# A change to a kernel

A Trainium2 kernel in Tile for eight cores. Each change is traced through the code before it is run; then its result is given, and at the end why.

## The inputs

From the reference program:

~~~python
D_MODEL = 1024
BATCH = 1
SEQ = 256
DEPTH = 2
N_MIXERS = 2
N_HEADS = 8
HEAD_DIM = D_MODEL // N_HEADS
ATTN_WIDTH = N_HEADS * HEAD_DIM
BLOCK = 256
TOPK_BLOCKS = 3
QUERY_CHUNK = 32
CONV_WIDTH = 3
D_FF = int(math.ceil((8 * D_MODEL / 3) / 256) * 256)
N_ATTN_LAYERS = (DEPTH + 1) // 2
N_CONV_LAYERS = DEPTH // 2
EPS = 1e-6
kernel_name = "hybrid_moba_shortconv_adaln"
_drawn_inputs = setup_float32
def setup_float32(seed: int = 0) -> dict:
    key = jax.random.key(0)
    ks = jax.random.split(key, 16)
    f32 = jnp.float32
    nrm = lambda k, shape, s: (jax.random.normal(k, shape, f32) * s)
    return {
        "x": nrm(ks[0], (BATCH, SEQ, D_MODEL), 1.0),
        "c": nrm(ks[1], (BATCH, D_MODEL), 1.0),
        "w_ada": nrm(ks[2], (DEPTH, D_MODEL, 6 * D_MODEL), 0.5 * D_MODEL ** -0.5),
        "b_ada": nrm(ks[3], (DEPTH, 6 * D_MODEL), 0.02),
        "norm_mix": 1.0 + nrm(ks[4], (DEPTH, D_MODEL), 0.02),
        "norm_ffn": 1.0 + nrm(ks[5], (DEPTH, D_MODEL), 0.02),
        "w_qkv": nrm(ks[6], (N_ATTN_LAYERS, D_MODEL, 3 * ATTN_WIDTH), D_MODEL ** -0.5),
        "w_o": nrm(ks[7], (N_ATTN_LAYERS, ATTN_WIDTH, D_MODEL), ATTN_WIDTH ** -0.5),
        "q_gain": 1.0 + nrm(ks[8], (N_ATTN_LAYERS, HEAD_DIM), 0.02),
        "k_gain": 1.0 + nrm(ks[9], (N_ATTN_LAYERS, HEAD_DIM), 0.02),
        "w_in": nrm(ks[10], (N_CONV_LAYERS, D_MODEL, 3 * D_MODEL), D_MODEL ** -0.5),
        "conv_w": nrm(ks[11], (N_CONV_LAYERS, CONV_WIDTH, D_MODEL), CONV_WIDTH ** -0.5),
        "w_out": nrm(ks[12], (N_CONV_LAYERS, D_MODEL, D_MODEL), D_MODEL ** -0.5),
        "w_gate_up": nrm(ks[13], (DEPTH, D_MODEL, 2 * D_FF), D_MODEL ** -0.5),
        "w_down": nrm(ks[14], (DEPTH, D_FF, D_MODEL), D_FF ** -0.5),
    }
def setup_float32(seed=0):
    import zlib
    import numpy as np
    out = dict(_drawn_inputs(seed))
    spreads = {}
    factors = {'norm_mix': 4.619, 'norm_ffn': 6.491, 'q_gain': 8.0, 'k_gain': 8.0}
    for name, (base, spread) in spreads.items():
        noise = np.random.default_rng([zlib.crc32(name.encode()), seed]).standard_normal(out[name].shape)
        drawn = base * np.exp(spread * noise) if base else spread * noise
        out[name] = __import__('jax').numpy.asarray(drawn.astype(out[name].dtype))
    for name, factor in factors.items():
        out[name] = (out[name] * factor).astype(out[name].dtype)
    return out
def setup_inputs():
    return {k: jnp.asarray(v).astype(jnp.bfloat16) for k, v in setup_float32(0).items()}
~~~

## The kernel

This version passes the check below. Lines that stand in the diff are not repeated here, as marked.

~~~python
from concourse import bass, mybir
ALL = ("core_a", "core_b", "hbm")
BF = mybir.dt.bfloat16
F32 = mybir.dt.float32
AF = mybir.ActivationFunctionType
OP = mybir.AluOpType
# ... lines 7 to 13 stand in the diff
def input_shard_spec():
    return {
        "c": (None, ALL),
        "w_ada": (None, ALL, None),
        "w_o": (None, None, ALL),
        "w_out": (None, None, ALL),
        "w_down": (None, ALL, None),
        "conv_w": (None, None, ALL),
    }
def kernel(tc, ins, outs):
    nc = tc.nc
    out = outs[0]
    with (
        tc.sbuf_pool(name="w", bufs=1) as wp,
        tc.sbuf_pool(name="a", bufs=1) as ap,
        tc.sbuf_pool(name="t", bufs=3) as tp,
        tc.sbuf_pool(name="g", bufs=6) as gp,
        tc.psum_pool(name="psA", bufs=4) as psA,
        tc.psum_pool(name="psS", bufs=2) as psS,
        tc.psum_pool(name="psT", bufs=1) as psT,
        tc.psum_pool(name="psW", bufs=1) as psW,
        tc.manual_schedule(),
    ):
        V, S, T, G, Y = nc.vector, nc.scalar, nc.tensor, nc.gpsimd, nc.sync
        def bank():
            return psA.tile([128, 512], F32, name="mm")
        def small():
            return psS.tile([128, 512], F32, name="sm")
        cT = ap.tile([128, 1], BF, name="cT")
        wada = [wp.tile([128, 2048], BF, name=f"wada{i}") for i in range(6)]
        xt = [ap.tile([128, 1024], BF, name=f"xt{h}") for h in H]
        Y.dma_start(out=cT[:], in_=ins["c"].rearrange("o p -> p o"))
        S.dma_start(out=wada[0][:], in_=ins["w_ada"][0, :, 0:2048])
        for h in H:
            Y.dma_start(out=xt[h][:], in_=ins["x"][0, h * 128 : (h + 1) * 128, :])
        epst = ap.tile([128, 1], F32, name="epst")
        V.memset(epst[:], EPS)
        onb = ap.tile([128, 512], BF, name="onb")
        V.memset(onb[:], 1.0)
        onf = ap.tile([128, 128], F32, name="onf")
        V.memset(onf[:], 1.0)
        idf = ap.tile([128, 128], F32, name="idf")
        G.memset(idf[:], 0.0)
        G.affine_select(out=idf[:], in_=idf[:], compare_op=OP.not_equal, fill=1.0, base=0,
                        pattern=[[-1, 128]], channel_multiplier=1)
        negm = ap.tile([128, 128], BF, name="negm")
        G.memset(negm[:], 0.0)
        G.affine_select(out=negm[:], in_=negm[:], compare_op=OP.is_ge, fill=-1e30, base=0,
                        pattern=[[-1, 128]], channel_multiplier=1)
        idb = ap.tile([128, 128], BF, name="idb")
        V.tensor_copy(idb[:], idf[:])
        cu = ap.tile([128, 258], BF, name="cu")
        V.memset(cu[:, 0:2], 0.0)
        vpid = V.partition_id()
        tpid = T.partition_id()
        pw = psW.tile([128, 512], F32, name="warm")
        def warm(n):
            for _ in range(n):
                T.matmul(pw[:], lhsT=onb[:, 0:128], rhs=onb[:], start=True, stop=True)
        S.preload_act_table_set(LNEXP)
        prm = ap.tile([128, 128], BF, name="prm")
        prm2 = ap.tile([5, 128], BF, name="prm2")
        Y.dma_start(out=prm[0:96, :], in_=ins["b_ada"].rearrange("l (m f) -> (l m) f", f=128))
        Y.dma_start(out=prm[96:112, :], in_=ins["norm_mix"].rearrange("l (m f) -> (l m) f", f=128))
        Y.dma_start(out=prm[112:128, :], in_=ins["norm_ffn"].rearrange("l (m f) -> (l m) f", f=128))
        e = ap.tile([128, 1], F32, name="e")
        S.activation(e[:], cT[:], AF.Exp, scale=-1.0)
        pid = Y.partition_id()
        wq = [wp.tile([128, 8, 128], BF, name=f"wq{c}") for c in range(3)]
        wo = wp.tile([128, 8, 128], BF, name="wo")
        gu = [[wp.tile([128, 4, 352], BF, name=f"gu{l}_{i}") for i in range(4)] for l in range(2)]
        wd = [[wp.tile([FT[j], 1024], BF, name=f"wd{l}_{j}") for j in range(3)] for l in range(2)]
# ... lines 86 to 115 stand in the diff
        wis = [wiv[:, :, c, bass.ds(pid * 128, 128)] for c in range(3)]
        for kh in range(2):
            for c in (1, 0):
                load_cols(wq[c], wqs[c], (kh,))
        load(prm2[0:1, :], ins["q_gain"][:, :])
        load(prm2[1:2, :], ins["k_gain"][:, :])
        load(prm2[2:5, :], ins["conv_w"][0])
        load_cols(wq[2], wqs[2])
# ... lines 124 to 146 stand in the diff
        z_r = [ap.tile([128, 8, 128], BF, name=f"z_r{h}") for h in H]
        pd_s = [[ap.tile([128, 8, 128], BF, name=f"pd_s{i}_{h}") for h in H] for i in range(2)]
# ... lines 149 to 165 stand in the diff
                S.activation(ln[:, 0:n], src, AF.Ln, bias=epst[:])
                S.activation(dst, ln[:, 0:n], AF.Exp, scale=-0.5)
            V.tensor_scalar(e[:], e[:], 1.0, None, OP.add)
            V.reciprocal(e[:], e[:])
            scf = ap.tile([128, 1], F32, name="scf")
            V.tensor_mul(scf[:], cT[:], e[:])
            sc2 = ap.tile([128, 2], BF, name="sc2")
            V.tensor_copy(sc2[:, 0:1], scf[:])
            V.tensor_tensor(sc2[:, 1:2], scf[:], sc2[:, 0:1], OP.subtract)
            mods = ap.tile([128, 2, 6, 8], F32, name="mods")
            modsv = mods[:].rearrange("p l c k -> p (l c k)")
            prmT = ap.tile([128, 128], F32, name="prmT")
            prm2T = ap.tile([128, 5], F32, name="prm2T")
            def ada_mm(g):
                n = ada_n[g]
                ps = small()
                pv = ps[:, 0 : 2 * n].rearrange("p (m t) -> p m t", t=2)
                for m in range(n):
                    T.matmul(pv[:, m, :], lhsT=wada[ada_w[g][m // 16]][:, (m % 16) * 128 : (m % 16 + 1) * 128],
                             rhs=sc2[:], start=True, stop=True)
                return pv
            def ada_send(g, pv):
# ... lines 188 to 194 stand in the diff
            warm(4)
            ada_send(0, ada_mm(0))
            ms = ap.tile([128, 2], F32, name="ms")
            rt = ap.tile([128, 2], F32, name="rt")
            xTt = [ap.tile([128, 4, 256], BF, name=f"xT{i}") for i in range(2)]
            xT = [xTt[k // 4][:, k % 4, :] for k in range(8)]
            px = [psA.tile([128, 4, 256], BF, name="mm") for _ in range(2)]
            for h in H:
                for k in range(8):
                    T.transpose(px[k // 4][:, k % 4, h * 128 : (h + 1) * 128], xt[h][:, k * 128 : (k + 1) * 128], idb[:])
                junk = tp.tile([128, 1024], BF, name="junk")
                S.activation(junk[:], xt[h][:], AF.Square, scale=1.0 / 32, accum_out=ms[:, h : h + 1])
            V.tensor_copy(xTt[0][:], px[0][:])
            V.tensor_copy(xTt[1][:], px[1][:])
            pt = psT.tile([128, 1024], BF, name="tp")
            T.transpose(pt[:, 0:128], prm[:], idb[:])
            for h in H:
                T.transpose(pt[:, 256 + h * 128 : 384 + h * 128], xt[h][:, bass.ds(tpid * 128, 128)], idb[:])
            V.tensor_copy(prmT[:], pt[:, 0:128])
            warm(5)
            rsq(rt[:], ms[:])
            ada_recv(0)
            s0 = ap.tile([128, 8], F32, name="s0")
            V.scalar_tensor_tensor(s0[:], mods[:, 0, 1, :], 1.0, prmT[:, 96:104], OP.add, OP.mult)
            shb = ap.tile([128, 8, 2], BF, name="shb")
            V.tensor_copy(shb[:, :, 0], mods[:, 0, 0, :])
            V.tensor_tensor(shb[:, :, 1], mods[:, 0, 0, :], shb[:, :, 0], OP.subtract)
            dgs = []
            for h in H:
                dg = tp.tile([128, 128], F32, name="dg")
                V.tensor_scalar(dg[:], idf[:], rt[:, h : h + 1], None, OP.mult)
                dgs.append(dg)
            prb = small()
            for h in H:
                T.matmul(prb[:, h * 128 : (h + 1) * 128], lhsT=onf[:], rhs=dgs[h][:], start=True, stop=True)
            xh = ap.tile([128, 8, 256], BF, name="xh")
            xl = ap.tile([128, 8, 256], BF, name="xl")
            rb = ap.tile([128, 256], F32, name="rb0")
            gqk = ap.tile([128, 1], F32, name="gqk")
            gown = ap.tile([128, 4], F32, name="gown")
            pb = small()
            pbv = pb[:, 0:6].rearrange("p (c t) -> p c t", t=2)
            bq = ap.tile([128, 3], F32, name="bq")
            bqs = ap.tile([128, 2], F32, name="bqs")
            psq, psk = bank(), bank()
            for k in range(8):
                S.activation(xh[:, k, :], xT[k], AF.Copy, scale=s0[:, k : k + 1])
                V.scalar_tensor_tensor(xl[:, k, :], xT[k], s0[:, k : k + 1], xh[:, k, :], OP.mult, OP.subtract)
                if k == 0:
                    V.tensor_copy(rb[:], prb[:, 0:256])
                if k == 4:
                    V.tensor_copy(
                        gown[:], prmT[:, 96:128].rearrange("p (i k) -> p i k", k=8)[:, :, bass.ds(vpid, 1)].rearrange("p i k -> p (i k)"))
                for t, xx in enumerate((xh, xl)):
                    for c, ps in ((1, psk), (0, psq)):
                        T.matmul(ps[:, 0:256], lhsT=wq[c][:, k, :], rhs=xx[:, k, :],
                                 start=(k == 0 and t == 0), stop=(k == 7 and t == 1))
                if k == 5:
                    for c in range(2):
                        for j in range(8):
                            T.matmul(pbv[:, c, :], lhsT=wq[c][:, j, :], rhs=shb[:, j, :], start=(j == 0), stop=(j == 7))
                if k == 7:
                    V.tensor_reduce(bq[:, 0:2], pbv[:, 0:2, :], AX.X, OP.add)
                    V.tensor_scalar(bqs[:], bq[:, 0:2], 128.0 ** -0.5, None, OP.mult)
            T.transpose(pt[:, 128:133], prm2[:], idb[0:5, 0:5])
            psv = bank()
            def value(h):
                for k in range(8):
                    T.matmul(psv[:, h * 128 : (h + 1) * 128], lhsT=xh[:, k, h * 128 : (h + 1) * 128],
                             rhs=wq[2][:, k, :], start=(k == 0), stop=(k == 7))
            value(0)
            tq = ap.tile([128, 256], F32, name="tq")
            tk = ap.tile([128, 256], F32, name="tk")
            sqk = ap.tile([128, 256], BF, name="sqk")
            sqq = ap.tile([128, 256], BF, name="sqq")
            V.tensor_tensor(tk[:], psk[:, 0:256], rb[:], OP.mult)
            S.activation(sqk[:], tk[:], AF.Square, scale=128.0 ** -0.5, bias=bqs[:, 1:2])
            V.tensor_copy(prm2T[:], pt[:, 128:133])
            V.tensor_tensor(tq[:], psq[:, 0:256], rb[:], OP.mult)
            S.activation(sqq[:], tq[:], AF.Square, scale=128.0 ** -0.5, bias=bqs[:, 0:1])
            kn = ap.tile([128, 256], F32, name="kn")
            V.tensor_scalar(gqk[:], prm2T[:, 0:1], prm2T[:, 1:2], 128.0 ** -0.5, OP.mult, OP.mult)
            V.tensor_scalar(kn[:], tk[:], bq[:, 1:2], None, OP.add)
            qf = ap.tile([128, 256], F32, name="qf")
            V.tensor_scalar(qf[:], tq[:], bq[:, 0:1], gqk[:], OP.add, OP.mult)
            for k in range(8):
                T.matmul(pbv[:, 2, :], lhsT=wq[2][:, k, :], rhs=shb[:, k, :], start=(k == 0), stop=(k == 7))
            V.tensor_reduce(bq[:, 2:3], pbv[:, 2:3, :], AX.X, OP.add)
            pk = small()
            T.matmul(pk[:, 0:256], lhsT=onb[:, 0:128], rhs=sqk[:], start=True, stop=True)
            for h in H:
                T.matmul(pk[:, 256 + h : 257 + h], lhsT=sqq[:, h * 128 : (h + 1) * 128], rhs=onb[:, 0:1], start=True, stop=True)
            ss = []
            for h in H:
                n = 128 * (h + 1)
                s = bank()
                if h:
                    T.matmul(s[:, 0:128], lhsT=qf[:, 128:256], rhs=kn[:, 0:128], start=True, stop=True)
                T.matmul(s[:, n - 128 : n], lhsT=idb[:], rhs=negm[:], start=True, stop=False)
                T.matmul(s[:, n - 128 : n], lhsT=qf[:, h * 128 : (h + 1) * 128], rhs=kn[:, n - 128 : n], start=False, stop=True)
                ss.append(s)
            value(1)
            vt = ap.tile([128, 2, 128], BF, name="vt")
            rk = ap.tile([128, 258], F32, name="rk")
            lnk = ap.tile([128, 258], F32, name="lnk")
            S.activation(lnk[:], pk[:, 0:258], AF.Ln, bias=epst[:])
            S.activation(rk[:], lnk[:], AF.Exp, scale=-0.5)
            rq = rk[:, 256:258]
            mx = ap.tile([128, 2], F32, name="mx")
            nb = ap.tile([128, 2], F32, name="nb")
            rs = ap.tile([128, 2], F32, name="rs")
            P = ap.tile([128, 2, 256], BF, name="P")
            ada1 = ada_mm(1)
            sc = ap.tile([128, 2, 256], F32, name="sc")
            for h in H:
                n = 128 * (h + 1)
                V.tensor_tensor_reduce(out=sc[:, h, 0:n], in0=ss[h][:, 0:n], in1=rk[:, 0:n], scale=rq[:, h : h + 1], scalar=-3.0e38,
                                       op0=OP.mult, op1=OP.max, accum_out=mx[:, h : h + 1])
                V.tensor_scalar(nb[:, h : h + 1], mx[:, h : h + 1], -1.0, None, OP.mult)
                S.activation(P[:, h, 0:n], sc[:, h, 0:n], AF.Exp, bias=nb[:, h : h + 1], accum_out=rs[:, h : h + 1])
            for h in H:
                S.activation(vt[:, h, :], psv[:, h * 128 : (h + 1) * 128], AF.Copy, scale=rt[:, h : h + 1])
            xo = [[ap.tile([128, 128], F32, name=f"xo{i}_{h}") for h in H] for i in range(4)]
            for h in H:
                V.tensor_copy(xo[0][h][:], pt[:, 256 + h * 128 : 384 + h * 128])
            ada_send(1, ada1)
            pT = psT.tile([128, 1024], BF, name="tp")
            for h in H:
                n = 128 * (h + 1)
                V.reciprocal(rs[:, h : h + 1], rs[:, h : h + 1])
                V.tensor_scalar(P[:, h, 0:n], P[:, h, 0:n], rs[:, h : h + 1], None, OP.mult)
                PT = tp.tile([128, 2, 128], BF, name="PT")
                for j in range(h + 1):
                    T.transpose(pT[:, (h + j) * 128 : (h + j + 1) * 128], P[:, h, j * 128 : (j + 1) * 128], idb[:])
                V.tensor_copy(PT[:, 0 : h + 1, :], pT[:, h * 128 : h * 128 + n].rearrange("p (i t) -> p i t", t=128))
                po = bank()
# ... lines 331 to 368 stand in the diff
                r = ap.tile([128, 1, 128], F32, name=f"rb{i}_{h}")
                rsq(r[:, 0, :], ps[:, 0:128])
# ... lines 371 to 465 stand in the diff
                        ps = bank()
                        for s in range(4):
                            for j in range(3):
                                d = q * 4 + s
                                T.matmul(ps[:, s * 128 : (s + 1) * 128], lhsT=wd[l][j][:, d * 128 : (d + 1) * 128],
                                         rhs=f[0 : FT[j], j, :], start=(j == 0), stop=(j == 2))
                        pv = ps[:].rearrange("p (s t) -> p s t", s=4)
                        if q == 0:
# ... lines 474 to 542 stand in the diff
                V.tensor_copy(f_s[h][:], pf[h][:, 0:128])
                gather(f_r[h], f_s[h])
                Y.dma_start(out=out[0, h * 128 : (h + 1) * 128, :], in_=f_r[h][:].rearrange("p r f -> p (r f)"))
~~~

## The check

Each version is built for the chip and then run in the instruction-level simulator with its race detector on. The run must end, and the outputs must be finite and agree with the reference within bounds. A version can fail by a data race, a semaphore race, a deadlock, NaN or inf, wrong values, a read of memory that it has not written, or a refusal by the build. The simulator fills memory that was never written with NaN and refuses most reads of bytes that still belong to an earlier tile. Tile gives a tile its slot at its first write; tiles of one tag take their slots in the order in which the code first writes them, while other ready work may be reordered; a deadlock over slots is found when the kernel is built.

## Change 1, to the kernel above

~~~diff
--- before.py
+++ after.py
@@ -7,7 +7,6 @@
 AX = mybir.AxisListType
 EPS = 1e-6
 FT = (128, 128, 96)
-DEPTH = 5
 LNEXP = "natural_log_exp_and_others"
 SILU = "silu_and_others"
 H = range(2)
@@ -86,30 +85,29 @@
         win = [wp.tile([128, 8, 128], BF, name=f"win{c}") for c in range(3)]
         wou = wp.tile([128, 8, 128], BF, name="wou")
         flow = []
-        def load(dst, src, gate=None):
+        def load(dst, src, depth=5, gate=None):
             d = Y.dma_start(out=dst, in_=src)
             sync = mybir.DependencyInfo(mybir.DependencyClass.Sync, mybir.DependencyReason.DATA)
-            if len(flow) >= DEPTH:
-                tc.add_manual_dep(d.ins, flow[-DEPTH].ins.name, sync, reason="paced load")
+            if len(flow) >= depth:
+                tc.add_manual_dep(d.ins, flow[-depth].ins.name, sync, reason="paced load")
             if gate is not None:
                 tc.add_manual_dep(d.ins, gate.ins.name, sync, reason="load behind an exchange")
             flow.append(d)
-        def load_gu(l, gate=None):
+        def load_gu(l, kh, **kw):
             guv = ins["w_gate_up"][l].rearrange("(k p) (c f) -> p k c f", p=128, c=2)
-            for kh in range(2):
-                for c in range(2):
-                    load(gu[l][c * 2 + kh][:], guv[:, kh * 4 : kh * 4 + 4, c, bass.ds(pid * 352, 352)], gate)
-        def load_wd(l, gate=None):
+            for c in range(2):
+                load(gu[l][c * 2 + kh][:], guv[:, kh * 4 : kh * 4 + 4, c, bass.ds(pid * 352, 352)], **kw)
+        def load_wd(l, **kw):
             for j in range(3):
-                load(wd[l][j][:], ins["w_down"][l, j * 128 : j * 128 + FT[j], :], gate)
-        def load_cols(dst, src, halves=(0, 1), gate=None):
+                load(wd[l][j][:], ins["w_down"][l, j * 128 : j * 128 + FT[j], :], **kw)
+        def load_cols(dst, src, halves=(0, 1), **kw):
             for kh in halves:
-                load(dst[:, kh * 4 : kh * 4 + 4, :], src[:, kh * 4 : kh * 4 + 4, :], gate)
-        def load_ada(i):
+                load(dst[:, kh * 4 : kh * 4 + 4, :], src[:, kh * 4 : kh * 4 + 4, :], **kw)
+        def load_ada(i, **kw):
             l, q = divmod(i, 3)
             for p in range(2):
                 load(wada[i][:, p * 1024 : p * 1024 + 1024],
-                     ins["w_ada"][l, :, q * 2048 + p * 1024 : q * 2048 + p * 1024 + 1024])
+                     ins["w_ada"][l, :, q * 2048 + p * 1024 : q * 2048 + p * 1024 + 1024], **kw)
         wqv = ins["w_qkv"][0].rearrange("(k p) (c f) -> p k c f", p=128, c=3)
         wqs = [wqv[:, :, c, bass.ds(pid * 128, 128)] for c in range(3)]
         wiv = ins["w_in"][0].rearrange("(k p) (c f) -> p k c f", p=128, c=3)
@@ -124,23 +122,18 @@
         load_ada(1)
         load_ada(2)
         load_cols(wo, ins["w_o"][0].rearrange("(k p) f -> p k f", p=128))
-        load_gu(0)
-        load_wd(0)
-        load_ada(3)
-        load_ada(4)
-        load_ada(5)
-        def load_conv(gate):
-            for c in (1, 2, 0):
-                load_cols(win[c], wis[c], gate=gate)
-            load_cols(wou, ins["w_out"][0].rearrange("(k p) f -> p k f", p=128), gate=gate)
-        ada_n = (16, 32, 48)
-        ada_w = ((0,), (1, 2), (3, 4, 5))
+        load_gu(0, 0)
+        load_gu(0, 1, depth=4)
+        ada_b = (0, 16, 48, 64)
+        ada_n = (16, 32, 16, 32)
+        ada_w = ((0,), (1, 2), (3,), (4, 5))
         ada_s = [ap.tile([128, n], F32, name=f"adas{i}") for i, n in enumerate(ada_n)]
         ada_r = [ap.tile([128, 8, n], F32, name=f"adar{i}") for i, n in enumerate(ada_n)]
         o_s = [ap.tile([128, 128], BF, name=f"o_s{h}") for h in H]
         o_r = [ap.tile([128, 8, 128], BF, name=f"o_r{h}") for h in H]
         xs_s = [[ap.tile([128, 128], BF, name=f"xs_s{i}_{h}") for h in H] for i in range(3)]
-        xs_r = [[ap.tile([128, 8, 128], BF, name=f"xs_r{i}_{h}") for h in H] for i in range(3)]
+        xs_e = [[ap.tile([128, 8, 129 - h], BF, name=f"xs_r{i}_{h}") for h in H] for i in range(3)]
+        xs_r = [[t[:, :, 0:128] for t in p] for p in xs_e]
         sq_s = [[ap.tile([1, 128], F32, name=f"sq_s{i}_{h}") for h in H] for i in range(3)]
         sq_r = [[ap.tile([8, 128], F32, name=f"sq_r{i}_{h}") for h in H] for i in range(3)]
         z_s = [ap.tile([128, 128], BF, name=f"z_s{h}") for h in H]
@@ -149,17 +142,19 @@
         pd_r = [[ap.tile([128, 8, 128], BF, name=f"pd_r{i}_{h}") for h in H] for i in range(2)]
         f_s = [ap.tile([128, 128], BF, name=f"f_s{h}") for h in H]
         f_r = [ap.tile([128, 8, 128], BF, name=f"f_r{h}") for h in H]
-        shared = [*ada_r, *o_r, *sum(xs_r, []), *sum(sq_r, []), *z_r, *sum(pd_r, []), *f_r]
+        shared = [*ada_r, *o_r, *sum(xs_e, []), *sum(sq_r, []), *z_r, *sum(pd_r, []), *f_r]
         with tc.collective(
             replica_groups=[list(range(8))], shared_outs=[t[:] for t in shared], sems=len(shared)
         ) as cc:
             sems = {id(t): s for t, s in zip(shared, cc.sems)}
-            def bcast(dst, src, **kw):
-                s = sems[id(dst)]
-                inc = cc.remote_dma_broadcast_einops(dst[:], src[:], remote_sem=s, **kw)
-                cc.wait_inc(s, inc, acquire=[dst[:]])
-            def gather(dst, src):
-                bcast(dst, src, repeat="R p f -> S p R f")
+            def bcast(tile, src, **kw):
+                dst = tile[:, :, 0:128] if len(tile.shape) == 3 and tile.shape[2] == 129 else tile[:]
+                sem = sems[id(tile)]
+                inc = cc.remote_dma_broadcast_einops(dst, src[:], remote_sem=sem, **kw)
+                cc.wait_inc(sem, inc, acquire=[dst])
+                return cc.last_trigger
+            def gather(tile, src):
+                return bcast(tile, src, repeat="R p f -> S p R f")
             def rsq(dst, src):
                 n = src.shape[-1]
                 ln = tp.tile([128, 256], F32, name="ln")
@@ -188,7 +183,7 @@
                 V.tensor_reduce(ada_s[g][:], pv, AX.X, OP.add)
                 gather(ada_r[g], ada_s[g])
             def ada_recv(g):
-                b = (0, 16, 48)[g]
+                b = ada_b[g]
                 sl = modsv[:, b : b + ada_n[g]]
                 V.tensor_reduce(sl, ada_r[g][:].rearrange("p r m -> p m r"), AX.X, OP.add)
                 V.tensor_add(sl, sl, prmT[:, b : b + ada_n[g]])
@@ -331,38 +326,33 @@
                 for j in range(h + 1):
                     T.matmul(po[:, 0:128], lhsT=vt[:, j, :], rhs=PT[:, j, :], start=(j == 0), stop=(j == h))
                 S.activation(o_s[h][:], po[:, 0:128], AF.Identity, bias=bq[:, 2:3])
-                gather(o_r[h], o_s[h])
+                o_sent = gather(o_r[h], o_s[h])
+            load_wd(0, depth=3, gate=o_sent)
             own = ap.tile([128, 12], F32, name="own")
             so = ap.tile([128, 3], F32, name="so")
             gs = ap.tile([128, 3], F32, name="gs")
-            shx = [ap.tile([128, 8], BF, name=f"shx{i}") for i in range(3)]
             xsc = [[ap.tile([128, 128], F32, name=f"xsc{i}_{h}") for h in H] for i in range(3)]
-            def own_mods(l):
-                V.tensor_copy(own[:, l * 6 : l * 6 + 6], mods[:, l, :, bass.ds(vpid, 1)].rearrange("p c k -> p (c k)"))
+            def own_mods(l, lo, hi):
+                V.tensor_copy(own[:, l * 6 + lo : l * 6 + hi], mods[:, l, lo:hi, bass.ds(vpid, 1)].rearrange("p c k -> p (c k)"))
             def norm_prep(i, l, csh, gcol, gate):
                 V.scalar_tensor_tensor(so[:, i : i + 1], own[:, l * 6 + csh + 1 : l * 6 + csh + 2], 1.0,
                                        gown[:, gcol : gcol + 1], OP.add, OP.mult)
                 V.tensor_tensor(gs[:, i : i + 1], so[:, i : i + 1], own[:, gate : gate + 1], OP.mult)
-                V.tensor_copy(shx[i][:], mods[:, l, csh, :])
+                V.tensor_copy(xs_e[i][0][:, :, 128], mods[:, l, csh, :])
             def prescale(i, h):
                 V.tensor_scalar(xsc[i][h][:], xo[i][h][:], so[:, i : i + 1], None, OP.mult)
-            ada_recv(1)
-            own_mods(0)
-            norm_prep(0, 0, 3, 2, 2)
-            for h in H:
-                prescale(0, h)
             def update(i, h, ps, gate):
-                d = V.scalar_tensor_tensor(xs_s[i][h][:], ps, gs[:, i : i + 1], xsc[i][h][:], OP.mult, OP.add)
-                gather(xs_r[i][h], xs_s[i][h])
+                V.scalar_tensor_tensor(xs_s[i][h][:], ps, gs[:, i : i + 1], xsc[i][h][:], OP.mult, OP.add)
+                sent = gather(xs_e[i][h], xs_s[i][h])
                 V.scalar_tensor_tensor(xo[i + 1][h][:], ps, own[:, gate : gate + 1], xo[i][h][:], OP.mult, OP.add)
-                return d
+                return sent
             def rows(i, h):
                 sq = tp.tile([128, 128], BF, name="sq")
                 S.activation(sq[:], xo[i + 1][h][:], AF.Square, scale=1.0 / 32)
                 p1 = small()
                 T.matmul(p1[0:1, 0:128], lhsT=onb[:, 0:1], rhs=sq[:], start=True, stop=True)
                 S.copy(sq_s[i][h][:], p1[0:1, 0:128])
-                bcast(sq_r[i][h], sq_s[i][h], repeat="R p f -> S (R p) f")
+                return bcast(sq_r[i][h], sq_s[i][h], repeat="R p f -> S (R p) f")
             def norm_recv(i, h):
                 ps = small()
                 T.matmul(ps[:, 0:128], lhsT=onf[0:8, :], rhs=sq_r[i][h][:], start=True, stop=True)
@@ -371,95 +361,78 @@
                 return r
             def two(r, m=128):
                 return r[0:m].to_broadcast([m, 2, 128])
-            def biases(i, blocks):
-                n = len(blocks)
-                ps = small()
-                b = ap.tile([128, n], F32, name=f"bias{i}")
-                for j, w in enumerate(blocks):
-                    m = w[0].shape[-1]
-                    for k in range(8):
-                        T.matmul(ps[0:m, j : j + 1], lhsT=w[k], rhs=shx[i][:, k : k + 1], start=(k == 0), stop=(k == 7))
-                if n == 3:
-                    V.tensor_copy(b[:], ps[:, 0:3])
-                else:
-                    pv = ps[:, 0:6].rearrange("p (c j) -> p c j", c=2)
-                    bv = b[:].rearrange("p (c j) -> p c j", c=2)
-                    V.tensor_copy(bv[:, :, 0:2], pv[:, :, 0:2])
-                    V.tensor_copy(bv[0:96, :, 2], pv[0:96, :, 2])
-                return b
             def colpar(xr, w):
                 ps = bank()
                 for k in range(8):
                     T.matmul(ps[:, 0:128], lhsT=w[:, k, :], rhs=xr[:, k, :], start=(k == 0), stop=(k == 7))
                 return ps[:, 0:128]
-            def gu_blocks(l):
-                return [
-                    [gu[l][c * 2 + k // 4][:, k % 4, j * 128 : j * 128 + FT[j]] for k in range(8)]
-                    for c in range(2) for j in range(3)
-                ]
-            def ffn(i, l, src, w, gate_col, early, fill1, fill2):
-                blocks = gu_blocks(l)
-                update(i, 0, colpar(src[0], w), gate_col)
-                if early:
-                    rows(i, 0)
-                b = biases(i, blocks)
-                last = update(i, 1, colpar(src[1], w), gate_col)
-                if not early:
-                    rows(i, 0)
-                warm(3)
+            def pair(ps, n, m=128):
+                return ps[0:m, 0 : 2 * n].rearrange("p (c t) -> p c t", c=2)
+            def ffn(i, l, hook):
+                def blk(c, j, k):
+                    return gu[l][c * 2 + k // 4][:, k % 4, j * 128 : j * 128 + FT[j]]
+                b = ap.tile([128, 3, 2], F32, name=f"bias{i}")
                 fs = [ap.tile([128, 3, 128], BF, name=f"f{l}_{h}") for h in H]
-                tg = {}
-                def gate_up(h, j):
+                tg, sg = {}, {}
+                def scaled(h, j, ps, r):
+                    m, n = FT[j], 129 - h
+                    pv = pair(ps, n, m)
+                    if h == 0:
+                        V.tensor_copy(b[0:m, j, :], pv[:, :, 128])
+                    t = gp.tile([128, 2, 128], F32, name="tg")
+                    V.tensor_tensor(t[0:m], pv[:, :, 0:128], two(r, m), OP.mult)
+                    tg[h, j] = t
+                def gate(h, j):
                     m = FT[j]
+                    sg[h, j] = gp.tile([128, 128], F32, name="sg")
+                    S.activation(sg[h, j][0:m], tg[h, j][0:m, 0, :], AF.Silu, bias=b[0:m, j, 0:1])
+                def prod(h, j):
+                    m = FT[j]
+                    V.scalar_tensor_tensor(fs[h][0:m, j, :], tg[h, j][0:m, 1, :], b[0:m, j, 1:2], sg[h, j][0:m], OP.add, OP.mult)
+                def full(h, j):
                     ps = bank()
                     for c in range(2):
                         for k in range(8):
-                            T.matmul(ps[0:m, c * 128 : (c + 1) * 128], lhsT=blocks[c * 3 + j][k], rhs=xs_r[i][h][:, k, :],
+                            T.matmul(ps[0 : FT[j], c * 128 : (c + 1) * 128], lhsT=blk(c, j, k), rhs=xs_e[i][h][:, k, :],
                                      start=(k == 0), stop=(k == 7))
                     return ps
-                def scaled(h, j, ps, r):
-                    m = FT[j]
-                    t = gp.tile([128, 2, 128], F32, name="tg")
-                    V.tensor_tensor(t[0:m], ps[0:m, 0:256].rearrange("p (c t) -> p c t", c=2), two(r, m), OP.mult)
-                    tg[h, j] = t
-                def gate(h, j):
-                    m = FT[j]
-                    t = tg[h, j]
-                    sg = gp.tile([128, 128], F32, name="sg")
-                    S.activation(sg[0:m], t[0:m, 0, :], AF.Silu, bias=b[0:m, j : j + 1])
-                    return sg
-                def prod(h, j, sg):
-                    m = FT[j]
-                    V.scalar_tensor_tensor(fs[h][0:m, j, :], tg[h, j][0:m, 1, :], b[0:m, 3 + j : 4 + j], sg[0:m], OP.add, OP.mult)
-                p0 = gate_up(0, 0)
-                rows(i, 1)
+                pa = [bank() for _ in range(3)]
+                def half(kh, j):
+                    for c in range(2):
+                        for k in range(kh * 4, kh * 4 + 4):
+                            T.matmul(pa[j][0 : FT[j], c * 129 : (c + 1) * 129], lhsT=blk(c, j, k), rhs=xs_e[i][0][:, k, :],
+                                     start=(k == 0 and c == 0), stop=(k == 7), skip_group_check=True)
+                half(0, 0)
+                sent = rows(i, 1)
+                half(0, 1)
+                half(0, 2)
                 rA = norm_recv(i, 0)
-                p1 = gate_up(0, 1)
-                scaled(0, 0, p0, rA)
-                scaled(0, 1, p1, rA)
-                p2 = gate_up(0, 2)
+                half(1, 0)
+                scaled(0, 0, pa[0], rA)
+                half(1, 1)
+                scaled(0, 1, pa[1], rA)
                 rB = norm_recv(i, 1)
                 S.preload_act_table_set(SILU)
-                scaled(0, 2, p2, rA)
-                g00, g01, g02 = gate(0, 0), gate(0, 1), gate(0, 2)
-                fill1(last)
-                p0 = gate_up(1, 0)
-                scaled(1, 0, p0, rB)
-                prod(0, 0, g00)
-                prod(0, 1, g01)
-                g10 = gate(1, 0)
-                p1 = gate_up(1, 1)
-                prod(0, 2, g02)
-                scaled(1, 1, p1, rB)
-                g11 = gate(1, 1)
-                prod(1, 0, g10)
-                fill2()
-                p2 = gate_up(1, 2)
-                scaled(1, 2, p2, rB)
-                g12 = gate(1, 2)
-                prod(1, 1, g11)
-                prod(1, 2, g12)
-                S.preload_act_table_set(LNEXP)
+                half(1, 2)
+                scaled(0, 2, pa[2], rA)
+                for j in range(3):
+                    gate(0, j)
+                p = full(1, 0)
+                scaled(1, 0, p, rB)
+                gate(1, 0)
+                prod(0, 0)
+                prod(0, 1)
+                hook(0, sent)
+                p = full(1, 1)
+                scaled(1, 1, p, rB)
+                gate(1, 1)
+                prod(0, 2)
+                prod(1, 0)
+                p = full(1, 2)
+                scaled(1, 2, p, rB)
+                gate(1, 2)
+                prod(1, 1)
+                prod(1, 2)
                 for h in H:
                     f = fs[h]
                     for q in range(2):
@@ -474,69 +447,108 @@
                             S.copy(pd_s[l][h][:, 0:4, :], pv)
                         else:
                             V.tensor_copy(pd_s[l][h][:, 4:8, :], pv)
-                    bcast(pd_r[l][h], pd_s[l][h], rearrange="R p S f -> S p R f")
+                    sent = bcast(pd_r[l][h], pd_s[l][h], rearrange="R p S f -> S p R f")
+                    hook(1 + h, sent)
             dj = [ap.tile([128, 128], BF, name=f"dj{j}") for j in range(3)]
-            def prep1(gate):
-                load_conv(gate)
-                load_gu(1, gate)
-                ada_send(2, ada_mm(2))
-            def prep2():
-                ada_recv(2)
-                own_mods(1)
-                norm_prep(1, 1, 0, 1, 5)
-                norm_prep(2, 1, 3, 3, 8)
-                for h in H:
-                    prescale(1, h)
-                for j in range(3):
-                    V.tensor_scalar(dj[j][:], idf[:], prm2T[:, 2 + j : 3 + j], None, OP.mult)
-            ffn(0, 0, o_r, wo, 2, False, prep1, prep2)
-            warm(5)
+            ada_recv(1)
+            own_mods(0, 0, 6)
+            norm_prep(0, 0, 3, 2, 2)
+            for h in H:
+                prescale(0, h)
+            warm(2)
+            update(0, 0, colpar(o_r[0], wo), 2)
+            sent = update(0, 1, colpar(o_r[1], wo), 2)
+            rows(0, 0)
+            load_ada(3, depth=2, gate=sent)
+            for c in (1, 2, 0):
+                load_cols(win[c], wis[c], depth=3)
+            load_ada(4, depth=3)
+            warm(1)
+            def hook0(step, sent):
+                if step == 0:
+                    ada_send(2, ada_mm(2))
+                    for j in range(3):
+                        V.tensor_scalar(dj[j][:], idf[:], prm2T[:, 2 + j : 3 + j], None, OP.mult)
+                elif step == 1:
+                    ada_recv(2)
+                    own_mods(1, 0, 2)
+                    norm_prep(1, 1, 0, 1, 5)
+                else:
+                    S.preload_act_table_set(LNEXP)
+                    load_ada(5, depth=3, gate=sent)
+                    load_cols(wou, ins["w_out"][0].rearrange("(k p) f -> p k f", p=128), depth=3)
+                    for h in H:
+                        prescale(1, h)
+            ffn(0, 0, hook0)
+            warm(3)
             for h in H:
                 ps = bank()
                 for r in range(8):
                     T.matmul(ps[:, 0:128], lhsT=idb[:], rhs=pd_r[0][h][:, r, :], start=(r == 0), stop=(r == 7))
-                last = update(1, h, ps[:, 0:128], 5)
-            load_wd(1, last)
+                sent = update(1, h, ps[:, 0:128], 5)
+            load_gu(1, 0, depth=3, gate=sent)
             rows(1, 0)
             rows(1, 1)
-            warm(3)
-            cblk = [[win[c][:, k, :] for k in range(8)] for c in range(3)]
-            bb = biases(1, cblk)
-            for h in H:
-                prescale(2, h)
-            for h in H:
+            warm(1)
+            bb = ap.tile([128, 3], F32, name="bb")
+            pc, pcb, rbs = [], [], []
+            def conv_in(h, cols, n):
+                ps = bank()
+                for i, c in enumerate(cols):
+                    for k in range(8):
+                        T.matmul(ps[:, i * n : (i + 1) * n], lhsT=win[c][:, k, :], rhs=xs_e[1][h][:, k, :],
+                                 start=(k == 0), stop=(k == 7))
+                return ps
+            tcu = [tp.tile([128, 2, 128], F32, name="tcu") for _ in H]
+            t_u = [tp.tile([128, 128], F32, name="t_u") for _ in H]
+            t_b = [tp.tile([128, 128], F32, name="t_b") for _ in H]
+            def conv_mul(h):
+                n, o0 = 129 - h, h * 128
+                if h == 0:
+                    V.tensor_copy(bb[:, 1:3], pair(pc[h], n)[:, :, 128])
+                V.tensor_tensor(tcu[h][:], pair(pc[h], n)[:, :, 0:128], two(rbs[h]), OP.mult)
+                S.activation(t_u[h][:], tcu[h][:, 1, :], AF.Identity, bias=bb[:, 2:3])
+                if h == 0:
+                    V.tensor_copy(bb[:, 0:1], pcb[h][:, 128:129])
+                V.tensor_tensor(t_b[h][:], pcb[h][:, 0:128], rbs[h][:, 0, :], OP.mult)
+                V.scalar_tensor_tensor(cu[:, 2 + o0 : 130 + o0], tcu[h][:, 0, :], bb[:, 1:2], t_u[h][:], OP.add, OP.mult)
+            def conv_out(h):
                 o0 = h * 128
-                pc = bank()
-                for i, c in enumerate((1, 2)):
-                    for k in range(8):
-                        T.matmul(pc[:, i * 128 : (i + 1) * 128], lhsT=cblk[c][k], rhs=xs_r[1][h][:, k, :], start=(k == 0), stop=(k == 7))
-                if h == 0:
-                    rbs = [norm_recv(1, j) for j in H]
-                rb1 = rbs[h]
-                pcb = bank()
-                for k in range(8):
-                    T.matmul(pcb[:, 0:128], lhsT=cblk[0][k], rhs=xs_r[1][h][:, k, :], start=(k == 0), stop=(k == 7))
-                tcu = tp.tile([128, 2, 128], F32, name="tcu")
-                V.tensor_tensor(tcu[:], pc[:, 0:256].rearrange("p (c t) -> p c t", c=2), two(rb1), OP.mult)
-                t_u = tp.tile([128, 128], F32, name="t_u")
-                S.activation(t_u[:], tcu[:, 1, :], AF.Identity, bias=bb[:, 2:3])
-                t_b = tp.tile([128, 128], F32, name="t_b")
-                V.tensor_tensor(t_b[:], pcb[:, 0:128], rb1[:, 0, :], OP.mult)
-                V.scalar_tensor_tensor(cu[:, 2 + o0 : 130 + o0], tcu[:, 0, :], bb[:, 1:2], t_u[:], OP.add, OP.mult)
                 py = small()
                 for j in range(3):
                     T.matmul(py[:, 0:128], lhsT=dj[j][:], rhs=cu[:, j + o0 : j + 128 + o0], start=(j == 0), stop=(j == 2))
-                V.scalar_tensor_tensor(z_s[h][:], t_b[:], bb[:, 0:1], py[:, 0:128], OP.add, OP.mult)
-                gather(z_r[h], z_s[h])
+                V.scalar_tensor_tensor(z_s[h][:], t_b[h][:], bb[:, 0:1], py[:, 0:128], OP.add, OP.mult)
+                return gather(z_r[h], z_s[h])
+            pc.append(conv_in(0, (1, 2), 129))
+            rbs.append(norm_recv(1, 0))
+            pcb.append(conv_in(0, (0,), 129))
+            pc.append(conv_in(1, (1, 2), 128))
+            rbs.append(norm_recv(1, 1))
+            conv_mul(0)
+            conv_out(0)
+            pcb.append(conv_in(1, (0,), 128))
+            conv_mul(1)
+            sent = conv_out(1)
+            load_gu(1, 1, depth=3, gate=sent)
+            ada_send(3, ada_mm(3))
             dgg = ap.tile([128, 128], BF, name="dgg")
-            def prep3(gate):
-                V.tensor_scalar(dgg[:], idf[:], own[:, 11:12], None, OP.mult)
-            ffn(2, 1, z_r, wou, 8, True, prep3, lambda: None)
+            ada_recv(3)
+            own_mods(1, 2, 6)
+            norm_prep(2, 1, 3, 3, 8)
+            for h in H:
+                prescale(2, h)
+            V.tensor_scalar(dgg[:], idf[:], own[:, 11:12], None, OP.mult)
+            update(2, 0, colpar(z_r[0], wou), 8)
+            rows(2, 0)
+            sent = update(2, 1, colpar(z_r[1], wou), 8)
+            load_wd(1, depth=3, gate=sent)
+            warm(1)
+            ffn(2, 1, lambda step, sent: None)
             pf = []
             for h in H:
                 pf.append(bank())
                 T.matmul(pf[h][:, 0:128], lhsT=xo[3][h][:], rhs=idf[:], start=True, stop=False)
-            warm(4)
+            warm(2)
             for h in H:
                 for r in range(8):
                     T.matmul(pf[h][:, 0:128], lhsT=pd_r[1][h][:, r, :], rhs=dgg[:], start=False, stop=(r == 7))
~~~

### Trace

1. Hunks in diff order.
- `DEPTH` goes; `load` takes `depth=5, gate=None`; `load_gu` takes a half `kh`. Tiles `gu`, `wd`, `win`, `wada`, `wou` keep their shapes.
- The ada groups become four: `ada_b = (0, 16, 48, 64)`, `ada_n = (16, 32, 16, 32)`. One more shared tile and semaphore.
- `xs_e[i][0]` is `[128, 8, 129]`, `xs_e[i][1]` is `[128, 8, 128]`; `shx` goes; `bcast` clips the 129 tiles to 128 columns and returns `cc.last_trigger`.
- `biases` goes; column 128 carries the shift through the main matmuls. `ffn` splits the first half into `half(kh, j)` over three `mm` banks.
- The conv holds `pc`, `pcb`, `rbs` for both halves. `LNEXP` preload moves into `hook0`.

2. Loads. Every remaining call passes `gate` and `depth` by keyword, and `load_cols(wq[c], wqs[c], (kh,))` still binds `halves`. `flow[-depth]` always names an earlier load, so pacing adds no forward edge. Is `DEPTH` still read? Its only printed users were in `load`, which now says `depth`.

3. Can a gated load hold up what its own gate needs? Sync queue order after `load_gu(0, 1, depth=4)` is wd0, ada3, win, ada4, ada5, wou, gu1 half 0, gu1 half 1, wd1.
- wd0 waits on the second `o_r` trigger, which needs wq, wada0 and earlier work only.
- ada3 waits on the `update(0, 1)` trigger, which needs wo, `wada[1]` and `wada[2]`, all queued before wd0.
- ada5 waits on the second `pd_r[0]` trigger, which needs gu0, wd0 and, through `hook0` step 0, `wada[3]`: all earlier.
- gu1 half 0 waits on `update(1, 1)`, which needs only earlier loads. gu1 half 1 waits on `conv_out(1)`, which needs win. wd1 waits on `update(2, 1)`, which needs wou, `wada[4]` and `wada[5]`: all earlier.
No cycle forms. What object `cc.last_trigger` is lies in the library and is not printed; the code uses `gate.ins.name` on it.

4. Ada indices. `wada[i]` holds layer `i // 3`, two chunks of 1024. Group 2 has n = 16, so m = 0..15 reads `wada[3]`, layer 1 chunks 0 and 1, landing in `modsv[:, 48:64]`. Group 3 has m = 0..31: m = 15 reads `wada[4]`, m = 16 reads `wada[5]`, landing in 64:96, layer 1 chunks 2 to 5. The bias slice `prmT[:, 64:96]` ends where `norm_mix` starts. The totals of `ada_n` are 96 before and after, so bytes are unchanged.

5. Are the `own` columns written before use? `own_mods(0, 0, 6)` fills 0:6. At step 1, `own_mods(1, 0, 2)` fills 6:8; `norm_prep(1, 1, 0, 1, 5)` reads 7 and 5. Later `own_mods(1, 2, 6)` fills 8:12; `norm_prep(2, 1, 3, 3, 8)` reads 10 and 8, and `dgg` reads 11. `prescale(1, h)` reads `so[:, 1]` and `xo[1]`, both made. `prescale(2, h)` follows `update(1, h)`, which writes `xo[2]`.

6. Column 128. The writer is `V.tensor_copy(xs_e[i][0][:, :, 128], mods[:, l, csh, :])`: [128, 8] fp32 into bf16 with step 129, legal for VectorE in SBUF. For i = 0, 1 and 2 it stands before the code that sends or multiplies that tile. Reads are `xs_e[i][0][:, k, :]`, whose columns 0:128 come from the gather and 128 from this copy. No unwritten byte is read.

7. Can a peer's broadcast collide with that copy? For i = 2 a fast peer may send its `xs_s[2][0]` once it has all `z_r[0]` and all `ada_r[3]`, possibly before this core's `norm_prep(2, ...)`. The destination is `tile[:, :, 0:128]`: row R covers bytes 258R to 258R + 255, the copy writes bytes 258R + 256 and 257. The bytes are disjoint, so this order does not matter as far as the accesses are written. The Trainium skill's DMA page mentions read-modify-write on transfers under 512 B; it does not say that neighbouring bytes are rewritten. `acquire=[dst]` covers the bytes received, and `sems[id(tile)]` keys the full tile, which is in `shared`.

8. PSUM bits in `half`. For j = 0, `half(0, 0)` runs c = 0, k = 0 with start true, columns 0:129, then k = 1..3. Then c = 1, k = 0 has start false on columns 129:258. Does it add onto stale data? The Trainium skill's PSUM page says a first matmul clears the bits of the whole bank over the quadrants it writes, and a later matmul overwrites where the bit is clear. The c = 0 matmuls set columns 0:129 only, so c = 1 overwrites, and k = 1..3 add. `half(1, 0)` adds k = 4..7 to both. For j = 2, 96 partitions are three whole quadrants, the same for both c. Width 258 × 4 = 1032 bytes, inside one bank, and no other group shares it.

9. `full(1, j)` and `conv_in` start each column group separately. The second start clears the first group's bits after that group has ended, and the data stays.

10. Slots of `mm`, four. Two `colpar` banks come before each `ffn` and are freed by `update`. The three `pa` tiles are first written in order 0, 1, 2. `full(1, 0)` takes a fourth; `full(1, 1)` needs one freed, and `scaled(0, 0, pa[0], rA)` stands earlier on VectorE. `full(1, 2)` needs `pa[1]`, read by `scaled(0, 1, ...)`. In the conv `pc0`, `pcb0`, `pc1`, `pcb1` make exactly four, and nothing takes a fifth until `update(2, 0)`, after `conv_mul(0)`. No circular wait.

11. Slots of `sm`, two. `rows`, two `norm_recv`, `ada_mm(2)`: each is drained by ScalarE or VectorE work printed next to it. `py` is drained by the `z_s` instruction. `tg` and `sg` have six slots and six tiles per `ffn`; `tcu`, `t_u`, `t_b` use two of three.

12. Values of the folded bias. The old `shx` was also bf16 of the same `mods`, and the bias was not scaled by the row norm. `scaled` copies `pv[:, :, 128]` before scaling, also unscaled; `b[0:m, j, 0:1]` is gate and `1:2` up, as c = 0 and 1. In the conv `pair(pc[h], n)[:, :, 128]` gives c = 1, 2 to `bb[:, 1:3]`, and `pcb[0][:, 128:129]` gives `bb[:, 0:1]`. For h = 1, n = 128 matches `xs_e[i][1]`. `bb` and `b` are set at h = 0 and reused.

13. Conv halo: `conv_mul(0)` writes `cu` 2:130, `conv_out(0)` reads 0:130; `conv_mul(1)` writes 130:258, `conv_out(1)` reads 128:258. `dj` is built at step 0.

14. Activation sets. Between `SILU` and the moved `LNEXP` preload, ScalarE runs Silu and copies only. `rows(1, 0)` and the Ln/Exp of `norm_recv(1, ...)` come after step 2. The second `ffn` runs its norms before `SILU` and needs no Ln afterwards.

15. Weighing. No access without a writer, no reused bank without a drain and no cycle was found. The riskiest new access is the local column 128 beside remote writes into the same tile, closed by `dst = tile[:, :, 0:128]`; next is the start-less c = 1 group, closed by the whole-bank clear of `start=(k == 0 and c == 0)`. The unseen parts are the library's handling of the strided destination and of `cc.last_trigger`. The forecast is a pass.

Verdict before the run: it passes the check (chance of passing: 78 in 100).

### Result

The version failed with a data race.

~~~text
concourse.bass_interp.WorkerRaceCondition: Worker process crashed during simulation: 1 (exit code 1), 2 (exit code 1), 3 (exit code 1), 4 (exit code 1), 5 (exit code 1), 6 (exit code 1), 8 (exit code 1)
Worker 1 raised bass_rust.RaceCondition: Multi-core race on xs_r0_0_227: prior op issued by core 0, current op issued by core 7 (detected on core 0)
WRITE(xs_r0_0_227) without proper synchronization with prior op WRITE(xs_r0_0_227) which is core 0 DVE instruction #61, but this WRITE is only synchronized with core 0 DVE instructions through #52.
The two writes touch different bytes of one aligned 4-byte SBUF block, which the hardware read-modify-writes as a unit.
Prior Instruction I-590 : DVE TensorCopy wait:S[DMAHOSTGEN0_88]>=16 out=[dt.bfloat16@xs_r0_0_227_set+128:[[1032, 128], [129, 8]]] in=[dt.float32@mods_271_set+24:[[96, 128], [1, 8]]]  layer=timed_kernel
Current Instruction I-605 :  PL RemoteDMABroadcastHostgenTriggerAnt wait:S[DVE_88]>=62 out=[dt.bfloat16@xs_r0_0_227_set:[[1032, 128], [129, 8], [1, 128]]] in=[dt.bfloat16@xs_s0_0_221_set:[[128, 128], [1, 128]]] contiguous_bytes=256 remote_sem=107 remote_sem_name=collective_6_88 local_sem_update=SyncUpdate(sync_type='semaphore', id=140, ant_name='DMAHOSTGEN1_88', update_mode='sem-add-imm', update_value=16, update_reg=None) src_stride_d=0 src_stride_i=262144 src_stride_j=0 dst_stride_s=258 dst_stride_i=262144 dst_stride_j=0 dim_i=128 dim_j=1 dst_shared=False cce=0 cce_dtype=0 replica_group_size= [cut]
Prior Instruction Traceback:
File "kernel.py", line 455, in kernel
norm_prep(0, 0, 3, 2, 2)
File "kernel.py", line 341, in norm_prep
V.tensor_copy(xs_e[i][0][:, :, 128], mods[:, l, csh, :])
Current Instruction Traceback:
File "kernel.py", line 459, in 
~~~

## Trying a fix

Core 0's VectorE copy into `xs_e[0][0][:, :, 128]` (DVE #61) and core 7's broadcast into the same tile are unordered; the broadcast is synchronized only through #52. Step 7 counts disjoint bytes, but the message requires disjoint aligned 4-byte blocks. The new width `129 - h` gives 258-byte rows. Core 7's row starts at byte 1806, while row 6's column 128 occupies 1804 and 1805: one block. In odd rows column 128 also shares a block with element 127; row 7 has them at 2062 and 2060. The instruction line and last traceback are cut. A repair must give column 128 its own block. With the copy and the sends where they stand, ordering every peer behind the copy would need another exchange; a 130-element row suffices. The same comprehension serves i = 1 and 2, and both readers of the wide tile must exclude the padding.

~~~diff
--- before.py
+++ after.py
@@ -133,5 +133,5 @@
         o_r = [ap.tile([128, 8, 128], BF, name=f"o_r{h}") for h in H]
         xs_s = [[ap.tile([128, 128], BF, name=f"xs_s{i}_{h}") for h in H] for i in range(3)]
-        xs_e = [[ap.tile([128, 8, 129 - h], BF, name=f"xs_r{i}_{h}") for h in H] for i in range(3)]
+        xs_e = [[ap.tile([128, 8, 130 - 2 * h], BF, name=f"xs_r{i}_{h}") for h in H] for i in range(3)]
         xs_r = [[t[:, :, 0:128] for t in p] for p in xs_e]
         sq_s = [[ap.tile([1, 128], F32, name=f"sq_s{i}_{h}") for h in H] for i in range(3)]
@@ -149,5 +149,5 @@
             sems = {id(t): s for t, s in zip(shared, cc.sems)}
             def bcast(tile, src, **kw):
-                dst = tile[:, :, 0:128] if len(tile.shape) == 3 and tile.shape[2] == 129 else tile[:]
+                dst = tile[:, :, 0:128] if len(tile.shape) == 3 and tile.shape[2] == 130 else tile[:]
                 sem = sems[id(tile)]
                 inc = cc.remote_dma_broadcast_einops(dst, src[:], remote_sem=sem, **kw)
@@ -401,5 +401,5 @@
                     for c in range(2):
                         for k in range(kh * 4, kh * 4 + 4):
-                            T.matmul(pa[j][0 : FT[j], c * 129 : (c + 1) * 129], lhsT=blk(c, j, k), rhs=xs_e[i][0][:, k, :],
+                            T.matmul(pa[j][0 : FT[j], c * 129 : (c + 1) * 129], lhsT=blk(c, j, k), rhs=xs_e[i][0][:, k, 0:129],
                                      start=(k == 0 and c == 0), stop=(k == 7), skip_group_check=True)
                 half(0, 0)
@@ -497,5 +497,5 @@
                 for i, c in enumerate(cols):
                     for k in range(8):
-                        T.matmul(ps[:, i * n : (i + 1) * n], lhsT=win[c][:, k, :], rhs=xs_e[1][h][:, k, :],
+                        T.matmul(ps[:, i * n : (i + 1) * n], lhsT=win[c][:, k, :], rhs=xs_e[1][h][:, k, 0:n],
                                  start=(k == 0), stop=(k == 7))
                 return ps
~~~

Row R now starts at byte 260R; received data ends at 260R + 255, and column 128 begins the aligned block at 260R + 256, shared only with unused column 129. All three wide tiles gain this layout. The reads stop at 129 columns, so no NaN padding enters a product, and `full` uses only the 128-column tile. Three tiles grow by 16 bytes per partition each. The first failure stopped early, so a later fault may still be hidden, but a pass is likelier. Chance of passing: 77 in 100.

The patched version passed the check.

The pass confirms that 260-byte rows clear the reported race and that no other fault stops the run; it was not run on a chip. The patch cures the fault, adds no order, and keeps the folded bias, giving up only 16 bytes per partition in each wide tile. "A repair must give column 128 its own block" is too strong: the copy could instead be ordered after the peers' writes, for instance if it is traced after the gather's `cc.wait_inc` and `acquire=` also covers column 128. The printed `acquire=[dst]` does not cover it. No run tested the i = 1 and 2 tiles alone.

## Why change 1 failed

An unordered local VectorE write and remote broadcast write conflict when they share an aligned 4-byte SBUF block, though their bytes differ; the message gives this rule for the hardware. The Trainium skill's DMA page says that SDMA read-modify-writes below 512 B (here 256 B).

Before the change each `xs_r` tile had 128 columns, a 256-byte pitch, and only broadcasts wrote it. The shift stood in a separate tile, `shx`.

The trace in hindsight. Step 7 reached the place and closed it wrongly: "The bytes are disjoint, so this order does not matter". It took byte-disjoint writes for independent, though it had itself cited the read-modify-write below 512 B and set it aside. Its own row pitch of 258, not a multiple of 4, was the warning.

Step 6's "it stands before the code that sends" concerns only this core's send and orders no peer. Step 7 then tried only i = 2, while the message names i = 0. For i = 1, `norm_prep` stands after the first `pd_r` broadcast, so the same race is likely there; no run showed it, and the patched version widens that tile too.

Step 3 left out that `ada1 = ada_mm(1)` puts `wada[1]` and `wada[2]` before the `po` matmuls on TensorE; both are loaded earlier, so its conclusion holds. Step 15 named the right access as riskiest and closed it with the slice, which limits bytes and not blocks.

To carry over. When a local engine's write and remote writes touch neighbouring bytes of SBUF unordered, as here, work out from the row pitch which aligned 4-byte blocks each write touches: disjoint bytes are not enough if they share a block. Either keep the blocks apart or order the writes.
